# A change to a kernel

A Trainium2 kernel in Tile for eight cores. Each change is traced through the code before it is run; then its result is given, and at the end why.

## The inputs

From the reference program:

~~~python
D_MODEL = 2048
BATCH = 1
SEQ = 256
DEPTH = 1
MIX_WIDTH = D_MODEL
GROUP_WIDTH = MIX_WIDTH // 4
HEAD_DIM = 128
N_HEADS_PER_MIXER = GROUP_WIDTH // HEAD_DIM
CHUNK = 128
SHORT_CONV = 3
CONFORMER_CONV = 31
POOL_WINDOWS = (2, 4, 8, 16)
POOL_GROUP = GROUP_WIDTH // len(POOL_WINDOWS)
D_FF = ((8 * D_MODEL // 3 + 255) // 256) * 256
PLE_DIM = 256
EPS = 1e-6
A_COLS = 2 * GROUP_WIDTH
B_COLS = 3 * GROUP_WIDTH
C_COLS = 2 * GROUP_WIDTH
D_COLS = GROUP_WIDTH
IN_COLS = A_COLS + B_COLS + C_COLS + D_COLS
kernel_name = "hybrid_sgu_conv_conformer_pool_trunk"
_drawn_inputs = setup_float32
def setup_float32(seed: int = 0) -> dict:
    key = jax.random.key(0)
    ks = jax.random.split(key, 24)
    f = jnp.float32
    L, D, G, H, hd = DEPTH, D_MODEL, GROUP_WIDTH, N_HEADS_PER_MIXER, HEAD_DIM
    nrm = lambda k, shape, scale: jax.random.normal(k, shape, f) * scale
    gain = lambda k, shape: 1.0 + 0.05 * jax.random.normal(k, shape, f)
    return {
        "x": jax.random.normal(ks[0], (BATCH, SEQ, D), f),
        "p": jax.random.normal(ks[1], (DEPTH, BATCH, SEQ, PLE_DIM), f),
        "norm_mix_g": gain(ks[2], (L, D)),
        "w_in": nrm(ks[3], (L, D, IN_COLS), D ** -0.5),
        "sgu_ln_g": gain(ks[4], (L, H, hd)),
        "sgu_ln_b": nrm(ks[5], (L, H, hd), 0.02),
        "sgu_w": nrm(ks[6], (L, H, CHUNK, CHUNK), CHUNK ** -0.5),
        "sgu_b": gain(ks[7], (L, H, CHUNK)),
        "sc_conv_w": nrm(ks[8], (L, SHORT_CONV, G), SHORT_CONV ** -0.5),
        "cf_conv_w": nrm(ks[9], (L, CONFORMER_CONV, G), CONFORMER_CONV ** -0.5),
        "cf_conv_b": nrm(ks[10], (L, G), 0.02),
        "cf_ln_g": gain(ks[11], (L, G)),
        "cf_ln_b": nrm(ks[12], (L, G), 0.02),
        "pool_w": nrm(ks[13], (L, len(POOL_WINDOWS), POOL_GROUP, POOL_GROUP), POOL_GROUP ** -0.5),
        "pool_scale": 0.5 + 0.1 * jax.random.normal(ks[14], (L, G), f),
        "w_out": nrm(ks[15], (L, MIX_WIDTH, D), MIX_WIDTH ** -0.5),
        "norm_ffn_g": gain(ks[16], (L, D)),
        "w_gate": nrm(ks[17], (L, D, D_FF), D ** -0.5),
        "w_up": nrm(ks[18], (L, D, D_FF), D ** -0.5),
        "w_down": nrm(ks[19], (L, D_FF, D), D_FF ** -0.5),
        "norm_ple_g": gain(ks[20], (L, D)),
        "w_ple_gate": nrm(ks[21], (L, D, D), D ** -0.5),
        "w_ple_proj": nrm(ks[22], (L, PLE_DIM, D), PLE_DIM ** -0.5),
        "final_norm_g": gain(ks[23], (D,)),
    }
def setup_float32(seed=0):
    import zlib
    import numpy as np
    out = dict(_drawn_inputs(seed))
    spreads = {}
    factors = {'sgu_ln_g': 5.978,
     'sgu_ln_b': 28.433,
     'sgu_b': 4.227,
     'cf_conv_b': 5.047,
     'cf_ln_g': 3.636,
     'cf_ln_b': 8.0,
     'norm_ple_g': 34.316,
     'pool_scale': 3.359,
     'norm_ffn_g': 3.495}
    for name, (base, spread) in spreads.items():
        noise = np.random.default_rng([zlib.crc32(name.encode()), seed]).standard_normal(out[name].shape)
        drawn = base * np.exp(spread * noise) if base else spread * noise
        out[name] = __import__('jax').numpy.asarray(drawn.astype(out[name].dtype))
    for name, factor in factors.items():
        out[name] = (out[name] * factor).astype(out[name].dtype)
    return out
def setup_inputs():
    return {k: jnp.asarray(v).astype(jnp.bfloat16) for k, v in setup_float32(0).items()}
~~~

## The kernel

This version passes the check below. Parts that the changes do not touch are left out, as marked.

~~~python
import concourse.bass as bass
from concourse import mybir
from concourse.masks import make_identity
ALL = ("core_a", "core_b", "hbm")
AB = ("core_a", "core_b")
BF = mybir.dt.bfloat16
F32 = mybir.dt.float32
ACT = mybir.ActivationFunctionType
ALU = mybir.AluOpType
# ... lines 10 to 15 stand in the diff
        "w_in": (None, None, ALL),
        "w_out": (None, None, ALL),
        "w_gate": (None, None, ALL),
        "w_up": (None, None, ALL),
        "w_down": (None, ALL, None),
        "w_ple_gate": (None, None, ALL),
        "w_ple_proj": (None, None, ALL),
        "sgu_ln_g": (None, AB, None),
        "sgu_ln_b": (None, AB, None),
        "sgu_w": (None, AB, None, None),
        "sgu_b": (None, AB, None),
        "sc_conv_w": (None, None, AB),
        "cf_conv_w": (None, None, AB),
# ... lines 29 to 37 left out
def kernel(tc, ins, outs):
    with tc.manual_schedule(engines={ET.PE, ET.Pool, ET.SP, ET.DVE, ET.Activation}):
        body(tc, ins, outs)
def body(tc, ins, outs):
# ... lines 42 to 44 left out
    with tc.sbuf_pool(name="sb", bufs=1) as sb, tc.psum_pool(name="ps", bufs=1) as ps:
        def T(shape, dt, name, tag=None):
            return sb.tile(shape, dt, name=name, tag=tag or name)
        def big():
            return ps.tile([128, 512], F32, name="big", tag="big", bufs=4)
        def sm():
            return ps.tile([128, 512], F32, name="sm", tag="sm", bufs=4)
        zr = T([128, 8, 160], BF, "zr")
        cst = T([128, 8, 6], F32, "cst")
        obd = T([128, 8, 256], BF, "obd")
        oa = T([128, 8, 128], BF, "oa")
        o2 = T([128, 8, 128], BF, "o2")
        y1 = [T([128, 8, 256], BF, f"y1_{n}") for n in range(2)]
        s1 = [T([128, 8, 1], F32, f"s1_{n}") for n in range(2)]
        pr0 = T([128, 8, 256], BF, "pr0")
        pr1 = [T([128, 8, 128], BF, f"pr1_{j}") for j in range(2)]
# ... lines 61 to 69 stand in the diff
                sem_i[0] += 1
                inc = cc.remote_dma_broadcast_einops(dst[:], src, remote_sem=s, **kw)
                cc.wait_inc(s, inc, acquire=[dst[:]])
                return cc.last_trigger
            GATHER = "R p c -> S p R c"
            onesb = T([128, 128], BF, "onesb")
            nc.vector.memset(onesb[:], 1.0)
            ident = T([128, 128], BF, "ident")
            make_identity(nc, ident[:])
            wq = []
            def wload(dst, src, after=None, deep=None):
                i = nc.sync.dma_start(out=dst, in_=src)
                if deep and len(wq) >= deep:
                    tc.add_manual_dep(i.ins, wq[-deep].ins.name, SYNC, reason="pace")
                if after is not None:
                    tc.add_manual_dep(i.ins, after.ins.name, SYNC, reason="gate")
                wq.append(i)
            x = ins["x"][0]
# ... lines 88 to 99 stand in the diff
            nc.scalar.dma_start(out=stk[31:34, :], in_=ins["sc_conv_w"][0])
            sguw = T([128, 128], BF, "sguw")
            nc.scalar.dma_start(out=sguw[:], in_=ins["sgu_w"][0, 0])
            poolw = T([128, 128], BF, "poolw")
            nc.scalar.dma_start(out=poolw[:], in_=ins["pool_w"][0, 0])
            def sload(dst, src):
                nc.gpsimd.dma_start(out=dst, in_=src)
            sload(stv[0:1, :], ins["sgu_ln_g"][0])
            sload(stv[1:2, :], ins["cf_ln_g"][:, :])
            sload(stv[2:3, :], ins["cf_ln_b"][:, :])
            sload(stv[3:4, :], ins["pool_scale"][:, :])
            sload(stv[4:6, :], ins["norm_ffn_g"][0].rearrange("(k p) -> k p", p=128))
            sload(stv[6:8, :], ins["norm_ple_g"][0].rearrange("(k p) -> k p", p=128))
            sgulb = T([1, 128], BF, "sgulb")
            sload(sgulb[:], ins["sgu_ln_b"][0])
            sgub = T([1, 128], BF, "sgub")
            sload(sgub[:], ins["sgu_b"][0])
            cfb = T([1, 128], BF, "cfb")
            sload(cfb[:], ins["cf_conv_b"][:, :])
# ... lines 119 to 142 stand in the diff
            for q in range(4):
                cs = slice(512 * q, 512 * q + 512)
                later.append((wd[:, 0:5, cs], wdn[0:640, cs].rearrange("(k p) c -> p k c", p=128)))
            late = T([128, 8192], BF, "late", "w_in")
            wple = late[:, 0:4096].rearrange("p (k c) -> p k c", k=16)
            parts_ = late[:, 4096:8192].rearrange("p (n s c) -> p n s c", n=2, s=8)
            wp = ins["w_ple_gate"][0].rearrange("(k p) c -> p k c", p=128)
            for q in range(2):
                later.append((wple[:, 8 * q:8 * q + 8, :], wp[:, 8 * q:8 * q + 8, :]))
            gfin = T([128, 256], BF, "gfin")
            later.append((gfin[:], ins["final_norm_g"][:].partition_broadcast(128)))
            def more(count, after=None, deep=None):
                for i in range(count):
                    if later:
# ... lines 157 to 163 stand in the diff
            nc.vector.memset(tab[:, 1:8:2, 0:1], 1.0)
            nc.vector.memset(tab[:, 2:8, 1:2], 1.0)
            nc.vector.memset(tab[:, 4:8, 2:3], 1.0)
# ... lines 167 to 182 stand in the diff
                    nc.tensor.matmul(b[:, 0:128], onesb[:], onesb[:], start=True, stop=True)
            warm(26)
            gp_ = sm()
            nc.tensor.matmul(gp_[:, 0:16], gm[:], ident[0:16, 0:16], start=True, stop=True)
            g_mix = T([128, 16], F32, "g_mix")
            nc.vector.tensor_copy(g_mix[:], gp_[:, 0:16])
            xT = T([128, 16, 256], BF, "xT")
            ssx = T([128, 2], F32, "ssx")
            rx = T([128, 2], F32, "rx")
            rxb = T([128, 256], F32, "rxb")
# ... lines 193 to 216 stand in the diff
            bsgu = T([128, 128], F32, "bsgu")
            pos = T([128, 128], F32, "pos")
            nc.gpsimd.iota(pos[:], pattern=[[1, 128]], base=1, channel_multiplier=0, allow_small_or_imprecise_dtypes=True)
            nc.gpsimd.memset(zs[:, 0:8:2, 0:32], 0.0)
            nc.gpsimd.tensor_copy(identf[:], ident[:])
            def make_diag(eng, a, b):
                eng.tensor_tensor(out=diag[:, a:b, :], in0=ident[:].unsqueeze(1).to_broadcast([128, b - a, 128]), in1=cvw[:, a:b].unsqueeze(2).to_broadcast([128, b - a, 128]), op=ALU.mult)
# ... lines 224 to 291 stand in the diff
            th = T([128, 160], F32, "th")
            nc.scalar.activation(th[:], zr[:, 6, :], ACT.Tanh, scale=0.5)
            guv = T([128, 2, 128], BF, "guv")
            nc.scalar.activation(guv[:, 1, :], zr[:, 1, 32:160], ACT.Gelu_apprx_tanh)
            nc.scalar.activation(guv[:, 0, :], zr[:, 0, 32:160], ACT.Gelu_apprx_tanh)
            hc = T([128, 160], BF, "hc")
# ... lines 298 to 364 stand in the diff
                    nc.tensor.matmul(sp_[:, 0:1], sq[:, 128 * j:128 * j + 128], onesb[:, 0:1], start=(j == 0), stop=(j == 1))
                so = T([128, 1], F32, name)
                nc.vector.tensor_copy(so[:], sp_[:, 0:1])
                return so
            def total_r(parts, name):
# ... lines 370 to 403 stand in the diff
                    nc.scalar.activation(sq[:, js], hps[n][j][:, 0:128], ACT.Square)
                for j in range(2):
                    js = slice(128 * j, 128 * j + 128)
                    nc.vector.tensor_copy(h1[n][:, js], hps[n][j][:, 0:128])
                sqs.append(sq)
# ... lines 409 to 420 stand in the diff
                nc.vector.memset(acts[n][64:128, 5, :], 0.0)
            v2 = lambda ap: ap.rearrange("p (j t) -> p j t", j=2)
            def gate_up(n, g):
                act, rb = acts[n], rbs[n]
                gp = big()
                w = wgu[g]
# ... lines 427 to 439 stand in the diff
                u_ = sb.tile([128, 256], F32, name="ffu", tag="ffu", bufs=2)
                if g < 2:
                    nc.vector.tensor_tensor(out=v2(t_[:]), in0=v2(gp[:, 0:256]), in1=rb2, op=ALU.mult)
                    nc.scalar.activation(s_[:], t_[:], ACT.Silu)
                    nc.vector.tensor_tensor(out=v2(u_[:]), in0=v2(gp[:, 256:512]), in1=rb2, op=ALU.mult)
                    nc.vector.tensor_tensor(out=act[:, 2 * g:2 * g + 2, :], in0=v2(s_[:]), in1=v2(u_[:]), op=ALU.mult)
                else:
                    nc.scalar.activation(u_[0:64, 128:256], gp[64:128, 128:256], ACT.Copy)
                    nc.vector.tensor_tensor(out=t_[:, 0:128], in0=gp[:, 0:128], in1=rb[:], op=ALU.mult)
                    nc.vector.tensor_tensor(out=t_[0:64, 128:256], in0=gp[0:64, 128:256], in1=rb[0:64, :], op=ALU.mult)
                    nc.scalar.activation(s_[:, 0:128], t_[:, 0:128], ACT.Silu)
                    nc.scalar.activation(s_[0:64, 128:256], t_[0:64, 128:256], ACT.Silu)
                    nc.vector.tensor_tensor(out=u_[:, 0:128], in0=gp[:, 256:384], in1=rb[:], op=ALU.mult)
                    nc.vector.tensor_tensor(out=u_[0:64, 128:256], in0=u_[0:64, 128:256], in1=rb[0:64, :], op=ALU.mult)
                    nc.vector.tensor_tensor(out=act[:, 4, :], in0=s_[:, 0:128], in1=u_[:, 0:128], op=ALU.mult)
                    nc.vector.tensor_tensor(out=act[0:64, 5, :], in0=s_[0:64, 128:256], in1=u_[0:64, 128:256], op=ALU.mult)
            def down(n, cts, eng):
                dp = big()
                for c, ct in enumerate(cts):
                    for i, k in enumerate((4, 5, 0, 1, 2, 3)):
                        nc.tensor.matmul(dp[:, 128 * c:128 * c + 128], wd[:, k, 128 * ct:128 * ct + 128], acts[n][:, k, :], start=(i == 0), stop=(i == 5))
                return dp
            def evac(dst, src, i):
                if i % 2 == 0:
                    nc.vector.tensor_copy(dst, src)
                else:
                    nc.scalar.activation(dst, src, ACT.Copy)
            def down0():
                part = parts_[:, 0]
                for q in range(4):
                    dp = down(0, range(4 * q, 4 * q + 4), q)
                    evac(part[:, 2 * q:2 * q + 2, :].rearrange("p a b -> p (a b)"), dp[:], q)
                bcast(pr0, part, rearrange="R p S c -> S p R c")
            def down1(j):
                part = parts_[:, 1].rearrange("p s (j t) -> p j s t", j=2)[:, j]
                for q in range(2):
# ... lines 476 to 481 stand in the diff
                js = slice(128 * j, 128 * j + 128)
                hp = sm()
                for r_ in range(8):
                    src = pr0[:, r_, js] if n == 0 else pr1[j][:, r_, :]
                    nc.tensor.matmul(hp[:, 0:128], ident[:], src, start=(r_ == 0), stop=(r_ == 7))
                nc.vector.scalar_tensor_tensor(out=y2s[n][:, js], in0=hp[:, 0:128], scalar=vec[:, 6 + j:7 + j], in1=h1g[:, n, js], op0=ALU.mult, op1=ALU.add)
                if n == 1:
# ... lines 489 to 498 stand in the diff
                    k = 2 * r_ + j
                    lhs = y20[:, r_, 128 * j:128 * j + 128] if n == 0 else y21[j][:, r_, :]
                    nc.tensor.matmul(gp[:, 0:256], lhs, wple[:, k, :], start=(j == 0 and r_ == 0), stop=(j == 1 and r_ == 7))
# ... lines 502 to 530 stand in the diff
                    gate_up(n, g)
            down0()
            down1(0)
            for j in range(2):
                fold(0, j)
# ... lines 536 to 557 stand in the diff
~~~

## The check

Each version is built for the chip and then run in the instruction-level simulator with its race detector on. The run must end, and the outputs must be finite and agree with the reference within bounds. A version can fail by a data race, a semaphore race, a deadlock, NaN or inf, wrong values, a read of memory that it has not written, or a refusal by the build. The simulator fills memory that was never written with NaN and refuses most reads of bytes that still belong to an earlier tile. Tile gives a tile its slot at its first write; tiles of one tag take their slots in the order in which the code first writes them, while other ready work may be reordered; a deadlock over slots is found when the kernel is built. The race detector takes semaphore waits and drains, with what follows from them, as order. Queue order serves between TensorE's matmuls and transposes, except in the row-tile case below; on another engine it does not order a compute instruction's write after an earlier compute instruction's read, whatever the distance. It also counts as data races, when nothing orders them, two engines on one PSUM bank and 32-partition quadrant, reads included; two matmuls from different row tiles of one tiling mode into one bank and quadrant; and two Pool instructions in which different Q7 cores both read or both write the same 16 partitions, the cores being counted from each operand's start partition. A wait on an engine's compute instruction covers its earlier compute instructions. Most reads of SBUF or PSUM bytes last written under another tensor's name are refused, padding included.

## Change 1, to the kernel above

~~~diff
--- before.py
+++ after.py
@@ -10,6 +10,7 @@
 ET = mybir.EngineType
 EPS = 1e-6
 D = 2048
+SQD = float(D) ** 0.5
 GROUPS = [list(range(8))]
 def input_shard_spec():
     return {
@@ -61,9 +62,10 @@
         y20 = T([128, 8, 256], BF, "y20")
         y21 = [T([128, 8, 128], BF, f"y21_{j}") for j in range(2)]
         s2 = [T([128, 8, 1], F32, f"s2_{n}") for n in range(2)]
-        fo = [T([128, 8, 258], BF, f"fo_{n}") for n in range(2)]
-        shared = [zr, cst, obd, oa, o2, pr0, y20] + y1 + s1 + pr1 + y21 + s2 + fo
-        with tc.collective(replica_groups=GROUPS, shared_outs=[t[:] for t in shared], sems=19) as cc:
+        fo = [T([128, 8, 256], BF, f"fo_{n}") for n in range(2)]
+        s3 = [T([128, 8, 1], F32, f"s3_{n}") for n in range(2)]
+        shared = [zr, cst, obd, oa, o2, pr0, y20] + y1 + s1 + pr1 + y21 + s2 + fo + s3
+        with tc.collective(replica_groups=GROUPS, shared_outs=[t[:] for t in shared], sems=21) as cc:
             sem_i = [0]
             def bcast(dst, src, **kw):
                 s = cc.sems[sem_i[0]]
@@ -88,12 +90,15 @@
             xs = T([128, 2, D], BF, "xs")
             gm = T([16, 128], BF, "gm")
             nc.scalar.dma_start(out=gm[:], in_=ins["norm_mix_g"][0].rearrange("(k p) -> k p", p=128))
-            for n in range(2):
-                wload(xs[:, n, :], x[128 * n:128 * n + 128, :])
+            wload(xs[:, 0, :], x[0:128, :])
             w_in = T([128, 16, 512], BF, "w_in")
             win = ins["w_in"][0].rearrange("(k p) c -> p k c", p=128)
             for q in range(4):
                 wload(w_in[:, 4 * q:4 * q + 4, :], win[:, 4 * q:4 * q + 4, :], deep=3)
+                if q == 0:
+                    wload(xs[:, 1, :], x[128:256, :])
+            junk = T([128, D], BF, "junk")
+            nc.scalar.activation(junk[:, 0:1], onesb[:, 0:1], ACT.Gelu_apprx_tanh)
             stk = T([34, 128], BF, "stk")
             stv = T([8, 128], BF, "stv")
             nc.scalar.dma_start(out=stk[0:31, :], in_=ins["cf_conv_w"][0])
@@ -119,24 +124,25 @@
             pid_sp = nc.sync.partition_id()
             xo = T([128, 2, 256], BF, "xo")
             wload(xo[:], x[:, bass.ds(pid_sp * 256, 256)].rearrange("(n p) c -> p n c", p=128))
-            pn = T([128, 2, 256], BF, "pn")
-            wload(pn[:], ins["p"][0, 0].rearrange("(n p) c -> p n c", p=128))
-            wproj = T([128, 2, 256], BF, "wproj")
-            wload(wproj[:], ins["w_ple_proj"][0].rearrange("(k p) c -> p k c", p=128))
             w_out = T([128, 16, 256], BF, "w_out")
             wo = ins["w_out"][0].rearrange("(k p) c -> p k c", p=128)
-            wload(w_out[:, 8:16, :], wo[:, 8:16, :])
-            wgu = {2: T([128, 16, 448], BF, "wgu2"), 0: T([128, 16, 512], BF, "wgu0"), 1: T([128, 16, 512], BF, "wgu1")}
+            for q in (3, 2, 1):
+                wload(w_out[:, 4 * q:4 * q + 4, :], wo[:, 4 * q:4 * q + 4, :])
+            pn = T([128, 2, 256], BF, "pn")
+            wproj = T([128, 2, 256], BF, "wproj")
+            wgu = {g: T([128, 16, 512], BF, f"wgu{g}") for g in range(3)}
             wg = ins["w_gate"][0].rearrange("(k p) c -> p k c", p=128)
             wu = ins["w_up"][0].rearrange("(k p) c -> p k c", p=128)
             ORDER = (2, 0, 1)
-            later = [(w_out[:, 0:8, :], wo[:, 0:8, :])]
+            later = [(w_out[:, 0:4, :], wo[:, 0:4, :])]
             for g in ORDER:
-                cs = slice(256 * g, min(256 * g + 256, 704))
-                wd_ = cs.stop - cs.start
+                cs = slice(448, 704) if g == 2 else slice(256 * g, 256 * g + 256)
                 for w, off in ((wg, 0), (wu, 256)):
-                    for q in range(2):
-                        later.append((wgu[g][:, 8 * q:8 * q + 8, off:off + wd_], w[:, 8 * q:8 * q + 8, cs]))
+                    for q in range(4):
+                        later.append((wgu[g][:, 4 * q:4 * q + 4, off:off + 256], w[:, 4 * q:4 * q + 4, cs]))
+                if g == 2:
+                    later.append((pn[:], ins["p"][0, 0].rearrange("(n p) c -> p n c", p=128)))
+                    later.append((wproj[:], ins["w_ple_proj"][0].rearrange("(k p) c -> p k c", p=128)))
             wd = T([128, 6, D], BF, "wd")
             wdn = ins["w_down"][0]
             later.append((wd[0:64, 5, :], wdn[640:704, :]))
@@ -157,7 +163,7 @@
                         wload(*later.pop(0), after=after if i == 0 else None, deep=deep)
             onesf = T([128, 128], F32, "onesf")
             nc.vector.memset(onesf[:], 1.0)
-            mhalf = T([128, 8], F32, "mhalf")
+            mhalf = T([128, 2], F32, "mhalf")
             nc.vector.memset(mhalf[:], -0.5)
             tab = T([128, 8, 5], F32, "tab")
             nc.vector.memset(tab[:], 0.0)
@@ -167,16 +173,16 @@
             nc.vector.memset(tab[:, 6:8, 3:4], 1.0)
             for h in range(4):
                 nc.vector.memset(tab[:, 2 * h:2 * h + 2, 4:5], float(2 << h))
-            junk = T([128, D], BF, "junk")
-            nc.scalar.activation(junk[:, 0:1], onesb[:, 0:1], ACT.Gelu_apprx_tanh)
-            def rsqrt(dst, src, scale, n=1):
-                nc.vector.tensor_scalar(dst, src, scale, EPS, op0=ALU.mult, op1=ALU.add)
+            def rsqrt(dst, src, eps, n=1):
+                nc.gpsimd.tensor_scalar(dst, src, eps, None, op0=ALU.add)
                 nc.gpsimd.tensor_tensor(out=dst, in0=dst, in1=mhalf[:, 0:n], op=ALU.pow)
-            def rowcast(dst, col, dg):
-                nc.vector.tensor_scalar(dg[:], identf[:], col, None, op0=ALU.mult)
+            def rowcast(dst, cols):
                 b = sm()
-                nc.tensor.matmul(b[:, 0:128], onesf[:], dg[:], start=True, stop=True)
-                nc.vector.tensor_copy(dst, b[:, 0:128])
+                for i, col in enumerate(cols):
+                    nc.vector.tensor_scalar(dg[i][:], identf[:], col, SQD, op0=ALU.mult, op1=ALU.mult)
+                for i in range(len(cols)):
+                    nc.tensor.matmul(b[:, 128 * i:128 * i + 128], onesf[:], dg[i][:], start=True, stop=True)
+                nc.vector.tensor_copy(dst, b[:, 0:128 * len(cols)])
             def warm(n):
                 b = sm()
                 for _ in range(n):
@@ -193,24 +199,25 @@
             dg = [T([128, 128], F32, f"dg{i}") for i in range(2)]
             identf = T([128, 128], F32, "identf")
             zp = [big() for _ in range(4)]
-            nc.scalar.activation(junk[:], xs[:, 0, :], ACT.Square, accum_out=ssx[:, 0:1])
-            for n, k4 in ((0, 0), (0, 1), (0, 2), (0, 3), (1, 0), (1, 1), (1, 2), (1, 3)):
+            def tpose(n, k4):
                 tp = sm()
                 for k in range(4):
                     kk = 4 * k4 + k
                     nc.tensor.matmul(tp[:, 128 * k:128 * k + 128], xs[:, n, 128 * kk:128 * kk + 128], ident[:], start=True, stop=True)
                 ks = slice(4 * k4, 4 * k4 + 4)
-                if (n, k4) in ((0, 1), (0, 3), (1, 2)):
+                if k4 == 1:
                     for k in range(4):
                         kk = 4 * k4 + k
                         nc.scalar.activation(xT[:, kk, 128 * n:128 * n + 128], tp[:, 128 * k:128 * k + 128], ACT.Copy, scale=g_mix[:, kk:kk + 1])
                 else:
                     nc.vector.tensor_tensor(out=xT[:, ks, 128 * n:128 * n + 128], in0=tp[:].rearrange("p (k t) -> p k t", k=4), in1=g_mix[:, ks].unsqueeze(2).to_broadcast([128, 4, 128]), op=ALU.mult)
-            nc.scalar.activation(junk[:], xs[:, 1, :], ACT.Square, accum_out=ssx[:, 1:2])
+            def zmm(k4, n0, n1):
+                for c in range(4):
+                    for k in range(4 * k4, 4 * k4 + 4):
+                        nc.tensor.matmul(zp[c][:, 128 * n0:128 * n1], w_in[:, k, 128 * c:128 * c + 128], xT[:, k, 128 * n0:128 * n1], start=(k == 0), stop=(k == 15))
             zs = T([128, 8, 160], BF, "zs")
             diag = T([128, 34, 128], BF, "diag")
             vec = T([128, 8], F32, "vec")
-            vech = T([128, 8], F32, "vech")
             cvw = T([128, 34], F32, "cvw")
             wmT = T([128, 128], BF, "wmT")
             rw = T([1, 128], BF, "rw")
@@ -224,68 +231,56 @@
             me = T([128, 5], F32, "me")
             pid_v = nc.vector.partition_id()
             nc.vector.tensor_copy(me[:], tab[:, bass.ds(pid_v, 1), :].rearrange("p a c -> p (a c)"))
+            t0 = T([128, 1], F32, "t0")
+            rcnt = T([128, 128], F32, "rcnt")
             for k4 in range(4):
-                for c in range(4):
-                    for k in range(4 * k4, 4 * k4 + 4):
-                        nc.tensor.matmul(zp[c][:, 0:256], w_in[:, k, 128 * c:128 * c + 128], xT[:, k, :], start=(k == 0), stop=(k == 15))
-                if k4 == 0:
-                    cv_ps = sm()
-                    nc.tensor.matmul(cv_ps[:, 0:34], stk[:], ident[0:34, 0:34], start=True, stop=True)
-                    nc.vector.tensor_scalar(cvw[:, 0:31], cv_ps[:, 0:31], 0.5, None, op0=ALU.mult)
-                    nc.vector.tensor_copy(cvw[:, 31:34], cv_ps[:, 31:34])
-                    wt_ps = sm()
-                    nc.tensor.matmul(wt_ps[:, 0:128], sguw[:], ident[:], start=True, stop=True)
-                    nc.vector.tensor_copy(wmT[:], wt_ps[:, 0:128])
-                    nc.gpsimd.affine_select(out=wmT[:], in_=wmT[:], pattern=[[1, 128]], compare_op=ALU.is_ge, fill=0.0, base=0, channel_multiplier=-1)
-                    make_diag(nc.gpsimd, 31, 34)
-                    make_diag(nc.gpsimd, 23, 27)
-                    make_diag(nc.vector, 0, 12)
-                if k4 == 1:
-                    vp = sm()
-                    nc.tensor.matmul(vp[:, 0:8], stv[:], ident[0:8, 0:8], start=True, stop=True)
-                    nc.vector.tensor_copy(vec[:], vp[:, 0:8])
-                    nc.vector.tensor_scalar(vech[:], vec[:], 0.5, None, op0=ALU.mult)
-                    rsqrt(rx[:], ssx[:], 1.0 / D, 2)
-                    make_diag(nc.gpsimd, 12, 23)
-                    make_diag(nc.vector, 27, 31)
-                if k4 == 2:
-                    for n in range(2):
-                        rowcast(rxb[:, 128 * n:128 * n + 128], rx[:, n:n + 1], dg[n])
-            for c in range(4):
-                nc.vector.tensor_tensor(out=zs[:, 2 * c:2 * c + 2, 32:160], in0=zp[c][:, 0:256].rearrange("p (n t) -> p n t", n=2), in1=rxb[:].rearrange("p (n t) -> p n t", n=2), op=ALU.mult)
-                nc.scalar.activation(zs[:, 2 * c + 1, 0:32], zs[:, 2 * c, 128:160], ACT.Copy)
-            tz = bcast(zr, zs[:], rearrange="R p S t -> S p R t")
-            more(1, after=tz)
-            nc.gpsimd.memset(wd[64:128, 5, :], 0.0)
-            t0 = T([128, 1], F32, "t0")
+                tpose(0, k4)
+            nc.scalar.activation(junk[:], xs[:, 0, :], ACT.Square, accum_out=ssx[:, 0:1])
+            warm(6)
+            zmm(0, 0, 1)
+            for k4 in range(4):
+                tpose(1, k4)
+            nc.scalar.activation(junk[:], xs[:, 1, :], ACT.Square, accum_out=ssx[:, 1:2])
+            zmm(0, 1, 2)
+            cv_ps = sm()
+            nc.tensor.matmul(cv_ps[:, 0:34], stk[:], ident[0:34, 0:34], start=True, stop=True)
+            nc.vector.tensor_scalar(cvw[:, 0:31], cv_ps[:, 0:31], 0.5, None, op0=ALU.mult)
+            nc.vector.tensor_copy(cvw[:, 31:34], cv_ps[:, 31:34])
+            wt_ps = sm()
+            nc.tensor.matmul(wt_ps[:, 0:128], sguw[:], ident[:], start=True, stop=True)
+            nc.vector.tensor_copy(wmT[:], wt_ps[:, 0:128])
+            nc.gpsimd.affine_select(out=wmT[:], in_=wmT[:], pattern=[[1, 128]], compare_op=ALU.is_ge, fill=0.0, base=0, channel_multiplier=-1)
+            make_diag(nc.gpsimd, 31, 34)
+            make_diag(nc.vector, 0, 8)
             nc.vector.tensor_scalar(t0[:], me[:, 0:1], 128.0, None, op0=ALU.mult)
-            rcnt = T([128, 128], F32, "rcnt")
             nc.vector.tensor_scalar(rcnt[:], pos[:], t0[:, 0:1], me[:, 4:5], op0=ALU.add, op1=ALU.min)
             nc.vector.reciprocal(rcnt[:], rcnt[:])
+            zmm(1, 0, 2)
             rw_ps = sm()
             nc.tensor.matmul(rw_ps[0:1, 0:128], onesb[:, 0:1], wmT[:], start=True, stop=True)
             nc.scalar.activation(rw[:], rw_ps[0:1, 0:128], ACT.Copy)
+            vp = sm()
+            nc.tensor.matmul(vp[:, 0:8], stv[:], ident[0:8, 0:8], start=True, stop=True)
+            nc.scalar.activation(vec[:], vp[:, 0:8], ACT.Copy)
+            rsqrt(rx[:], ssx[:], EPS * D, 2)
+            make_diag(nc.gpsimd, 14, 31)
+            make_diag(nc.vector, 8, 14)
+            zmm(2, 0, 2)
+            rowcast(rxb[:], [rx[:, 0:1], rx[:, 1:2]])
             bs_ps = sm()
             nc.tensor.matmul(bs_ps[:, 0:128], sgulb[:], rw[:], start=True, stop=False)
             nc.tensor.matmul(bs_ps[:, 0:128], onesb[0:1, :], sgub[:], start=False, stop=True)
             nc.scalar.activation(bsgu[:], bs_ps[:, 0:128], ACT.Copy)
-            latef = T([128, 8, 256], F32, "latef", "xT")
-            h1 = [latef[:, n] for n in range(2)]
-            pph = [latef[:, 2 + n] for n in range(2)]
-            h2 = [latef[:, 4 + n] for n in range(2)]
-            h3 = [latef[:, 6 + n] for n in range(2)]
-            pT = T([128, 2, 256], BF, "pT")
-            for n in range(2):
-                tp = sm()
-                for k in range(2):
-                    nc.tensor.matmul(tp[:, 128 * k:128 * k + 128], pn[:, n, 128 * k:128 * k + 128], ident[:], start=True, stop=True)
-                nc.vector.tensor_copy(pT[:, :, 128 * n:128 * n + 128], tp[:, 0:256].rearrange("p (k t) -> p k t", k=2))
-            for n in range(2):
-                tp = sm()
-                for k in range(2):
-                    nc.tensor.matmul(tp[:, 0:256], pT[:, k, 128 * n:128 * n + 128], wproj[:, k, :], start=(k == 0), stop=(k == 1))
-                nc.scalar.activation(pph[n], tp[:, 0:256], ACT.Copy, scale=0.5)
-            warm(6)
+            zmm(3, 0, 2)
+            for c in range(4):
+                zi = nc.vector.tensor_tensor(out=zs[:, 2 * c:2 * c + 2, 32:160], in0=zp[c][:, 0:256].rearrange("p (n t) -> p n t", n=2), in1=rxb[:].rearrange("p (n t) -> p n t", n=2), op=ALU.mult)
+                nc.scalar.activation(zs[:, 2 * c + 1, 0:32], zs[:, 2 * c, 128:160], ACT.Copy)
+                if c == 2:
+                    gz = zi
+            bcast(zr, zs[:], rearrange="R p S t -> S p R t")
+            more(5, after=gz)
+            nc.gpsimd.memset(wd[64:128, 5, :], 0.0)
+            warm(12)
             obds = T([128, 256], BF, "obds")
             oas = T([128, 128], BF, "oas")
             os2 = T([128, 128], BF, "os2")
@@ -298,67 +293,86 @@
             nc.vector.tensor_tensor(out=hc[:], in0=zr[:, 4, :], in1=zr[:, 2, :], op=ALU.mult)
             hh = T([128, 160], BF, "hh")
             hhi = nc.vector.scalar_tensor_tensor(out=hh[:], in0=th[:], scalar=1.0, in1=zr[:, 5, :], op0=ALU.add, op1=ALU.mult)
-            more(1, after=hhi)
+            more(3, after=hhi)
+            nc.scalar.activation(junk[:, 0:1], onesb[:, 0:1], ACT.Silu)
             scp = sm()
             for j in range(3):
                 nc.tensor.matmul(scp[:, 0:128], diag[:, 31 + j, :], hc[:, 30 + j:158 + j], start=(j == 0), stop=(j == 2))
             vt = sm()
             nc.tensor.matmul(vt[:, 0:128], guv[:, 1, :], ident[:], start=True, stop=True)
             cp = sm()
-            for j in range(31):
-                nc.tensor.matmul(cp[:, 0:128], hh[:, 2 + j:130 + j], diag[:, j, :], start=(j == 0), stop=False)
-            nc.tensor.matmul(cp[:, 0:128], onesb[0:1, :], cfb[:], start=False, stop=True)
+            def conv(a, b):
+                for j in range(a, b):
+                    nc.tensor.matmul(cp[:, 0:128], hh[:, 2 + j:130 + j], diag[:, j, :], start=(j == 0), stop=False)
+            conv(0, 26)
             d = zr[:, 7, :]
             pa = T([128, 160], F32, "pa")
             pb = T([128, 160], F32, "pb")
             pc = T([128, 128], F32, "pc")
             pz = T([128, 128], BF, "pz")
-            nc.vector.tensor_tensor(out=pa[:, 1:160], in0=d[:, 1:160], in1=d[:, 0:159], op=ALU.add)
+            nc.gpsimd.tensor_tensor(out=pa[:, 1:160], in0=d[:, 1:160], in1=d[:, 0:159], op=ALU.add)
             vst6 = T([128, 6], F32, "vst6")
             vmv = T([128, 2], F32, "vmv")
             vr = T([128, 1], F32, "vr")
+            nc.vector.scalar_tensor_tensor(out=pb[:, 3:160], in0=pa[:, 1:158], scalar=me[:, 1:2], in1=pa[:, 3:160], op0=ALU.mult, op1=ALU.add)
             nc.vector.bn_stats(out=vst6[:], in_=vt[:, 0:128])
-            nc.vector.scalar_tensor_tensor(out=pb[:, 3:160], in0=pa[:, 1:158], scalar=me[:, 1:2], in1=pa[:, 3:160], op0=ALU.mult, op1=ALU.add)
+            nc.vector.scalar_tensor_tensor(out=pa[:, 7:160], in0=pb[:, 3:156], scalar=me[:, 2:3], in1=pb[:, 7:160], op0=ALU.mult, op1=ALU.add)
             nc.vector.bn_aggr(out=vmv[:], in_=vst6[:])
-            nc.vector.scalar_tensor_tensor(out=pa[:, 7:160], in0=pb[:, 3:156], scalar=me[:, 2:3], in1=pb[:, 7:160], op0=ALU.mult, op1=ALU.add)
-            rsqrt(vr[:], vmv[:, 1:2], 1.0)
+            rsqrt(vr[:], vmv[:, 1:2], EPS)
+            nc.vector.tensor_tensor(out=obds[:, 0:128], in0=scp[:, 0:128], in1=zr[:, 3, 32:160], op=ALU.mult)
             nc.vector.scalar_tensor_tensor(out=pb[:, 15:160], in0=pa[:, 7:152], scalar=me[:, 3:4], in1=pa[:, 15:160], op0=ALU.mult, op1=ALU.add)
-            nc.vector.tensor_tensor(out=obds[:, 0:128], in0=scp[:, 0:128], in1=zr[:, 3, 32:160], op=ALU.mult)
-            nc.vector.tensor_tensor(out=pc[:], in0=pb[:, 32:160], in1=rcnt[:], op=ALU.mult)
+            nc.gpsimd.tensor_tensor(out=pc[:], in0=pb[:, 32:160], in1=rcnt[:], op=ALU.mult)
+            nc.gpsimd.tensor_tensor(out=pz[:], in0=pc[:], in1=d[:, 32:160], op=ALU.subtract)
             vh = T([128, 128], BF, "vh")
             nc.vector.tensor_scalar(vh[:], vt[:, 0:128], vmv[:, 0:1], vr[:, 0:1], op0=ALU.subtract, op1=ALU.mult)
-            nc.vector.tensor_tensor(out=pz[:], in0=pc[:], in1=d[:, 32:160], op=ALU.subtract)
             spp = sm()
             nc.tensor.matmul(spp[:, 0:128], vh[:], wmT[:], start=True, stop=True)
-            pp = vt
-            nc.tensor.matmul(pp[:, 128:256], poolw[:], pz[:], start=True, stop=True)
-            nc.scalar.activation(obds[:, 128:256], pp[:, 128:256], ACT.Copy, scale=vec[:, 3:4])
+            pp = sm()
+            nc.tensor.matmul(pp[:, 0:128], poolw[:], pz[:], start=True, stop=True)
+            conv(26, 31)
+            nc.tensor.matmul(cp[:, 0:128], onesb[0:1, :], cfb[:], start=False, stop=True)
+            nc.scalar.activation(obds[:, 128:256], pp[:, 0:128], ACT.Copy, scale=vec[:, 3:4])
+            bcast(obd, obds[:], repeat=GATHER)
             st6 = T([128, 6], F32, "st6")
             nc.vector.bn_stats(out=st6[:], in_=cp[:, 0:128])
             bcast(cst, st6[:], repeat=GATHER)
-            bcast(obd, obds[:], repeat=GATHER)
             sp2 = T([128, 128], F32, "sp2")
             nc.vector.scalar_tensor_tensor(out=sp2[:], in0=spp[:, 0:128], scalar=vec[:, 0:1], in1=bsgu[:], op0=ALU.mult, op1=ALU.add)
             nc.vector.tensor_tensor(out=oas[:], in0=sp2[:], in1=guv[:, 0, :], op=ALU.mult)
-            t = bcast(oa, oas[:], repeat=GATHER)
-            more(1, after=t)
+            bcast(oa, oas[:], repeat=GATHER)
+            latef = T([128, 8, 256], F32, "latef", "xT")
+            h1 = [latef[:, n] for n in range(2)]
+            pph = [latef[:, 2 + n] for n in range(2)]
+            h2 = [latef[:, 4 + n] for n in range(2)]
+            h3 = [latef[:, 6 + n] for n in range(2)]
+            hps = [[big(), big()] for n in range(2)]
+            def xadd(n):
+                for j in range(2):
+                    nc.tensor.matmul(hps[n][j][:, 0:128], xo[:, n, 128 * j:128 * j + 128], ident[:], start=True, stop=False)
+            def omm(n, src, ks, base):
+                for j in range(2):
+                    for k in ks:
+                        gi = base(k)
+                        nc.tensor.matmul(hps[n][j][:, 0:128], w_out[:, k, 128 * j:128 * j + 128], src[:, 2 * (k % 4) + n, 128 * gi:128 * gi + 128], start=False, stop=(k == 11))
+            BDK = (4, 5, 6, 7, 12, 13, 14, 15)
+            for n in range(2):
+                xadd(n)
+            warm(4)
+            omm(0, obd, BDK, lambda k: 0 if k < 8 else 1)
             cm = T([128, 2], F32, "cm")
             nc.vector.bn_aggr(out=cm[:], in_=cst[:].rearrange("p (h n) c -> p n h c", n=2)[:, bass.ds(pid_v % 2, 1)].rearrange("p n h c -> p (n h) c"))
             cr = T([128, 1], F32, "cr")
-            rsqrt(cr[:], cm[:, 1:2], 1.0)
+            rsqrt(cr[:], cm[:, 1:2], EPS)
             ch = T([128, 128], BF, "ch")
-            nc.vector.tensor_scalar(ch[:], cp[:, 0:128], cm[:, 0:1], cr[:, 0:1], op0=ALU.subtract, op1=ALU.mult)
-            warm(16)
+            gc = nc.vector.tensor_scalar(ch[:], cp[:, 0:128], cm[:, 0:1], cr[:, 0:1], op0=ALU.subtract, op1=ALU.mult)
             chp = sm()
             nc.tensor.matmul(chp[:, 0:128], ch[:], ident[:], start=True, stop=True)
-            cth = T([128, 128], F32, "cth")
-            nc.scalar.activation(cth[:], chp[:, 0:128], ACT.Tanh, scale=vech[:, 1:2], bias=vech[:, 2:3])
-            cy = T([128, 128], F32, "cy")
-            nc.vector.tensor_scalar(cy[:], chp[:, 0:128], vech[:, 1:2], vech[:, 2:3], op0=ALU.mult, op1=ALU.add)
-            nc.vector.scalar_tensor_tensor(out=os2[:], in0=cth[:], scalar=1.0, in1=cy[:], op0=ALU.add, op1=ALU.mult)
-            t = bcast(o2, os2[:], repeat=GATHER)
-            more(2, after=t)
-            nc.scalar.activation(junk[:, 0:1], onesb[:, 0:1], ACT.Silu)
+            nc.scalar.activation(os2[:], chp[:, 0:128], ACT.Silu, scale=vec[:, 1:2], bias=vec[:, 2:3])
+            bcast(o2, os2[:], repeat=GATHER)
+            more(2, after=gc)
+            omm(1, obd, BDK, lambda k: 0 if k < 8 else 1)
+            for n in range(2):
+                omm(n, oa, range(4), lambda k: 0)
             def sumsq(sq, name):
                 sp_ = sm()
                 for j in range(2):
@@ -370,34 +384,20 @@
                 tot = T([128, 1], F32, name + "t")
                 nc.vector.tensor_reduce(out=tot[:], in_=parts, axis=mybir.AxisListType.X, op=ALU.add)
                 r = T([128, 1], F32, name + "r")
-                rsqrt(r[:], tot[:], 1.0 / D)
+                rsqrt(r[:], tot[:], EPS * D)
                 return r
-            hps = [[big(), big()] for n in range(2)]
-            for n in range(2):
-                for j in range(2):
-                    hs = hps[n][j][:, 0:128]
-                    nc.tensor.matmul(hs, xo[:, n, 128 * j:128 * j + 128], ident[:], start=True, stop=False)
-                    for k in (4, 5, 6, 7, 12, 13, 14, 15):
-                        gi = 0 if k < 8 else 1
-                        nc.tensor.matmul(hs, w_out[:, k, 128 * j:128 * j + 128], obd[:, 2 * (k % 4) + n, 128 * gi:128 * gi + 128], start=False, stop=False)
-            for n in range(2):
-                for j in range(2):
-                    hs = hps[n][j][:, 0:128]
-                    for k in range(4):
-                        nc.tensor.matmul(hs, w_out[:, k, 128 * j:128 * j + 128], oa[:, 2 * k + n, :], start=False, stop=False)
             h1g = T([128, 2, 256], F32, "h1g")
             mid = T([128, 8, 256], BF, "mid", "xs")
             sqs = []
             for n in range(2):
-                for j in range(2):
-                    hs = hps[n][j][:, 0:128]
-                    for k in range(8, 12):
-                        nc.tensor.matmul(hs, w_out[:, k, 128 * j:128 * j + 128], o2[:, 2 * (k % 4) + n, :], start=False, stop=(k == 11))
+                omm(n, o2, range(8, 12), lambda k: 0)
                 y1s = mid[:, n]
                 for j in range(2):
                     js = slice(128 * j, 128 * j + 128)
-                    nc.vector.tensor_scalar(y1s[:, js], hps[n][j][:, 0:128], vec[:, 4 + j:5 + j], None, op0=ALU.mult)
-                t = bcast(y1[n], y1s, repeat=GATHER)
+                    yi = nc.vector.tensor_scalar(y1s[:, js], hps[n][j][:, 0:128], vec[:, 4 + j:5 + j], None, op0=ALU.mult)
+                bcast(y1[n], y1s, repeat=GATHER)
+                if n == 0:
+                    more(2, after=yi)
                 sq = mid[:, 2 + n]
                 for j in range(2):
                     js = slice(128 * j, 128 * j + 128)
@@ -409,12 +409,23 @@
             for n in range(2):
                 so = sumsq(sqs[n], f"as{n}")
                 t = bcast(s1[n], so[:], repeat=GATHER)
-            more(100, after=t, deep=3)
-            nc.vector.tensor_copy(wgu[2][:, :, 192:256], wgu[2][:, :, 384:448])
+            more(100, after=t, deep=4)
+            nc.vector.tensor_copy(wgu[2][:, :, 256:320], wgu[2][:, :, 448:512])
             for n in range(2):
                 for j in range(2):
                     js = slice(128 * j, 128 * j + 128)
                     nc.vector.tensor_scalar(h1g[:, n, js], h1[n][:, js], vec[:, 6 + j:7 + j], None, op0=ALU.mult)
+            pT = T([128, 2, 256], BF, "pT")
+            for n in range(2):
+                tp = sm()
+                for k in range(2):
+                    nc.tensor.matmul(tp[:, 128 * k:128 * k + 128], pn[:, n, 128 * k:128 * k + 128], ident[:], start=True, stop=True)
+                nc.vector.tensor_copy(pT[:, :, 128 * n:128 * n + 128], tp[:, 0:256].rearrange("p (k t) -> p k t", k=2))
+            for n in range(2):
+                tp = sm()
+                for k in range(2):
+                    nc.tensor.matmul(tp[:, 0:256], pT[:, k, 128 * n:128 * n + 128], wproj[:, k, :], start=(k == 0), stop=(k == 1))
+                nc.scalar.activation(pph[n], tp[:, 0:256], ACT.Copy, scale=0.5)
             acts = [T([128, 6, 128], BF, f"act{n}") for n in range(2)]
             rbs = [T([128, 128], F32, f"rb{n}") for n in range(2)]
             for n in range(2):
@@ -427,13 +438,13 @@
                 if g < 2:
                     cols = [w[:, :, 128 * c:128 * c + 128] for c in range(4)]
                 else:
-                    cols = [w[:, :, 128 * c:128 * c + 128] for c in range(3)]
+                    cols = [w[:, :, c:c + 128] for c in (64, 192, 320)]
                 for c, wc in enumerate(cols):
                     for k in range(16):
                         nc.tensor.matmul(gp[:, 128 * c:128 * c + 128], wc[:, k], y1[n][:, k // 2, 128 * (k % 2):128 * (k % 2) + 128], start=(k == 0), stop=(k == 15))
                 if g == ORDER[0]:
                     r = total_r(s1[n][:, :, 0], f"f{n}")
-                    rowcast(rb[:], r[:, 0:1], dg[n])
+                    rowcast(rb[:], [r[:, 0:1]])
                 rb2 = rb[:].unsqueeze(1).to_broadcast([128, 2, 128])
                 t_ = sb.tile([128, 256], F32, name="fft", tag="fft", bufs=2)
                 s_ = sb.tile([128, 256], F32, name="ffs", tag="ffs", bufs=2)
@@ -476,6 +487,8 @@
                     dp = down(1, [2 * s + j for s in range(4 * q, 4 * q + 4)], q)
                     evac(part[:, 4 * q:4 * q + 4, :], dp[:].rearrange("p (s t) -> p s t", s=4), q)
                 bcast(pr1[j], part, rearrange="R p S c -> S p R c")
+            h2g = [T([128, 256], F32, f"h2g{n}") for n in range(2)]
+            pphg = [T([128, 256], F32, f"pphg{n}") for n in range(2)]
             y2s = [mid[:, 4 + n] for n in range(2)]
             sq2 = [mid[:, 6 + n] for n in range(2)]
             def fold(n, j):
@@ -489,10 +502,18 @@
                     bcast(y21[j], y2s[1][:, js], repeat=GATHER)
                 nc.vector.tensor_tensor(out=h2[n][:, js], in0=hp[:, 0:128], in1=h1[n][:, js], op=ALU.add)
                 nc.scalar.activation(sq2[n][:, js], h2[n][:, js], ACT.Square)
+            h2p = [[T([128, 256], BF, f"h2p{n}{i}") for i in range(2)] for n in range(2)]
+            def h2_split(n, j):
+                js = slice(128 * j, 128 * j + 128)
+                hi, lo = h2p[n]
+                nc.scalar.activation(hi[:, js], h2[n][:, js], ACT.Copy)
+                nc.vector.tensor_tensor(out=lo[:, js], in0=h2[n][:, js], in1=hi[:, js], op=ALU.subtract)
             def h2_t(n):
                 h2t = sm()
                 for j in range(2):
-                    nc.tensor.matmul(h2t[:, 128 * j:128 * j + 128], h2[n][:, 128 * j:128 * j + 128], identf[:], start=True, stop=True)
+                    js = slice(128 * j, 128 * j + 128)
+                    for i in range(2):
+                        nc.tensor.matmul(h2t[:, js], h2p[n][i][:, js], ident[:], start=(i == 0), stop=(i == 1))
                 return h2t
             def ple_mm(n, gp, j):
                 for r_ in range(8):
@@ -502,29 +523,31 @@
             def ple_r(n):
                 r = total_r(s2[n][:, :, 0], f"p{n}")
                 rh = T([128, 1], F32, f"rh{n}")
-                nc.vector.tensor_scalar(rh[:], r[:], 0.5, None, op0=ALU.mult)
+                nc.vector.tensor_scalar(rh[:], r[:], 0.5 * SQD, None, op0=ALU.mult)
                 return rh
+            def ple_pre(n, h2t):
+                nc.vector.tensor_tensor(out=h2g[n][:], in0=h2t[:, 0:256], in1=gfin[:], op=ALU.mult)
             def ple_out(n, gp, h2t, rh):
                 pt = T([128, 256], F32, f"pt{n}")
                 nc.scalar.activation(pt[:], gp[:, 0:256], ACT.Tanh, scale=rh[:, 0:1])
                 ph = T([128, 256], F32, f"ph{n}")
-                nc.vector.scalar_tensor_tensor(out=ph[:], in0=pt[:], scalar=1.0, in1=pph[n], op0=ALU.add, op1=ALU.mult)
-                nc.vector.tensor_tensor(out=h3[n], in0=h2t[:, 0:256], in1=ph[:], op=ALU.add)
-                fs = T([128, 258], BF, f"fs{n}")
+                fs = T([128, 256], BF, f"fs{n}")
                 fq = T([128, 1], F32, f"fq{n}")
+                nc.vector.scalar_tensor_tensor(out=ph[:], in0=pt[:], scalar=1.0, in1=pphg[n][:], op0=ALU.add, op1=ALU.mult)
+                nc.vector.tensor_tensor(out=fs[:], in0=h2g[n][:], in1=ph[:], op=ALU.add)
+                bcast(fo[n], fs[:], repeat=GATHER)
+                nc.vector.scalar_tensor_tensor(out=pt[:], in0=pt[:], scalar=1.0, in1=pph[n], op0=ALU.add, op1=ALU.mult)
+                nc.vector.tensor_tensor(out=h3[n], in0=h2t[:, 0:256], in1=pt[:], op=ALU.add)
                 nc.scalar.activation(junk[:, 0:256], h3[n], ACT.Square, accum_out=fq[:])
-                nc.vector.tensor_tensor(out=fs[:, 0:256], in0=h3[n], in1=gfin[:], op=ALU.mult)
-                nc.vector.tensor_copy(fs[:, 256:257], fq[:])
-                nc.vector.tensor_tensor(out=fs[:, 257:258], in0=fq[:], in1=fs[:, 256:257], op=ALU.subtract)
-                bcast(fo[n], fs[:], repeat=GATHER)
+                bcast(s3[n], fq[:], repeat=GATHER)
             fins = T([128, 2, 8, 256], BF, "fins", "diag")
             def final(n):
-                parts = T([128, 16], F32, f"fp{n}")
-                nc.vector.tensor_copy(parts[:].rearrange("p (r c) -> p r c", r=8), fo[n][:, :, 256:258])
-                r = total_r(parts[:], f"o{n}")
+                r = total_r(s3[n][:, :, 0], f"o{n}")
+                rs = T([128, 1], F32, f"rs{n}")
+                nc.gpsimd.tensor_scalar(rs[:], r[:], SQD, None, op0=ALU.mult)
                 fin = fins[:, n]
-                nc.vector.tensor_scalar(fin[:, 0:5, :], fo[n][:, 0:5, 0:256], r[:, 0:1], None, op0=ALU.mult)
-                nc.scalar.activation(fin[:, 5:8, :], fo[n][:, 5:8, 0:256], ACT.Copy, scale=r[:, 0:1])
+                nc.vector.tensor_scalar(fin[:, 0:5, :], fo[n][:, 0:5, :], r[:, 0:1], SQD, op0=ALU.mult, op1=ALU.mult)
+                nc.scalar.activation(fin[:, 5:8, :], fo[n][:, 5:8, :], ACT.Copy, scale=rs[:, 0:1])
                 nc.sync.dma_start(out=out[0, 128 * n:128 * n + 128, :], in_=fin.rearrange("p r c -> p (r c)"))
             for g in ORDER:
                 for n in range(2):
@@ -536,22 +559,30 @@
             bcast(y20, y2s[0], repeat=GATHER)
             so = sumsq(sq2[0], "bs0")
             bcast(s2[0], so[:], repeat=GATHER)
+            for j in range(2):
+                h2_split(0, j)
+            for n in range(2):
+                nc.gpsimd.tensor_tensor(out=pphg[n][:], in0=pph[n], in1=gfin[:], op=ALU.mult)
             down1(1)
+            rh0 = ple_r(0)
+            fold(1, 0)
             h2t0 = h2_t(0)
+            ple_pre(0, h2t0)
             gp0 = sm()
             ple_mm(0, gp0, 0)
+            fold(1, 1)
             ple_mm(0, gp0, 1)
-            rh0 = ple_r(0)
-            ple_out(0, gp0, h2t0, rh0)
-            fold(1, 0)
-            final(0)
-            fold(1, 1)
             so = sumsq(sq2[1], "bs1")
             bcast(s2[1], so[:], repeat=GATHER)
+            for j in range(2):
+                h2_split(1, j)
             h2t1 = h2_t(1)
             gp1 = sm()
+            ple_out(0, gp0, h2t0, rh0)
+            rh1 = ple_r(1)
+            ple_pre(1, h2t1)
             ple_mm(1, gp1, 0)
             ple_mm(1, gp1, 1)
-            rh1 = ple_r(1)
             ple_out(1, gp1, h2t1, rh1)
+            final(0)
             final(1)
~~~

### Trace

1. Hunks in order.
- `SQD` is a new constant, sqrt(2048).
- `fo` shrinks from 258 to 256 columns; `s3` (two tiles) joins `shared`; `sems` goes from 19 to 21.
- The `xs` and `w_in` loads are interleaved; `junk` and its Gelu warm-up move up.
- `w_out` is loaded in quarters, `wgu[2]` becomes 512 wide, and `pn`/`wproj` move into `later`.
- `mhalf` narrows to 2; `rsqrt` moves wholly to Pool; `rowcast` takes a list of columns and writes up to 256 columns of one `sm` bank.
- The transposes become `tpose(n, k4)`, and the input product becomes `zmm(k4, n0, n1)` on the four `big` banks `zp`.
- The small preparations are reordered between `zmm` calls; `vech` is removed; the `more` gates change.
- The mixer section moves work to Pool, splits the convolution 26 + 5, uses Silu for `os2`, and starts `hps` earlier through `xadd`/`omm`.
- `pT`/`pph` move after `more(100)`; the `wgu[2]` copy and column offsets change.
- The tail adds `h2g`, `pphg`, `h2p`, `s3`, `rs` and reorders the folds.

2. Semaphores. Broadcasts are `zr`, `obd`, `cst`, `oa`, `o2` (5), `y1` (2), `s1` (2), `pr0` (1), `pr1` (2), `y20` (1), `y21` (2), `s2` (2), `fo` (2), `s3` (2). The sum is 21, which is `sems=21`. Each call takes its own index, so no two share one.

3. Normalisation scale. `rsqrt(rx[:], ssx[:], EPS * D, 2)` gives (sum + EPS·D)^-0.5, and `SQD` times that is (sum/D + EPS)^-0.5. `rowcast` multiplies by `SQD`, `ple_r` by `0.5 * SQD`, and `final` by `SQD` on DVE and through `rs` on ACT. The layer norms pass plain `EPS` with a variance. `mhalf[:, 0:n]` needs n at most 2, as allocated. The Pool operands are SBUF tiles over all 128 partitions, so each core rereads its own partitions. The scales agree.

4. `wgu[2]`. `cs = slice(448, 704)` puts gate columns 448..703 at 0:256 and up columns 448..703 at 256:512. The copy moves 448:512 (up 640..703) to 256:320. Offset 64 then gives gate 512..639; offset 192 gives gate 640..703 followed by up 640..703; offset 320 gives up 512..639. This matches the `else` branch, which reads `gp[64:128, 128:256]` as up. The overwritten columns are up 448..511, which belong to g = 1 and are not used here.

5. Is `pn` loaded before `pT` reads it? The `later` order is `w_out` 0:4, four gate quarters, four up quarters, `pn`, `wproj`: positions 0 to 10. The gated calls `more(5)`, `more(3)`, `more(2)`, `more(2)` issue 12 entries. Both loads precede `pT` in the code, and Tile supplies the dependency.

6. `zmm` by hand. The code runs `zmm(0, 0, 1)`, then `zmm(0, 1, 2)`, then `zmm(1, 0, 2)`, `zmm(2, 0, 2)`, `zmm(3, 0, 2)`. The matmul is `nc.tensor.matmul(zp[c][:, 128 * n0:128 * n1], ..., start=(k == 0), stop=(k == 15))`. Each `zp[c]` is a `[128, 512]` F32 tile, 2048 bytes per partition, which is one whole bank.
- First call, c = 0: k = 0 has `start=True` on columns 0:128, clearing the bank's bits and setting those of 0:128. k = 1, 2, 3 accumulate there. The group is open, because `stop` only comes at k = 15.
- Second call, c = 0: k = 0 has `start=True` on columns 128:256 of the same bank, all four quadrants.

Question: does that second start touch columns 0:128? The Trainium skill's PSUM page says that a `first_mm` matmul clears the written bits over the whole 2 KiB bank on the quadrants it writes, whichever bytes it addresses, and leaves the data. Columns 0:128 therefore keep their partial sums with bits clear; k = 0..3 set only the bits of 128:256.

7. Following it on. `zmm(1, 0, 2)`, c = 0, k = 4 writes columns 0:256 with `start=False`. On 128:256 the bit is set, so the product is added. On 0:128 the bit is clear, so the product overwrites the sum of k = 0..3 and sets the bit. k = 5..15 then accumulate normally. The same holds for c = 1, 2 and 3, since each bank receives both starts. At the end tokens 0..127 hold the sum over k = 4..15 only, 1536 of 2048 contraction rows, while tokens 128..255 hold all of it.

8. Does anything order or reset this differently? `tc.manual_schedule` lists PE, and the skill states that TensorE matmuls start and complete in program order. Even if the two starts were exchanged, one half would lose its bits before its next matmul. Between them PE issues `tpose` and the Square-independent matmuls on `sm` banks, which do not restore bits of `zp`. No engine other than TensorE can change them. The fault holds on every schedule. It raises no error by the skill's account: the numbers are simply wrong.

9. Reach. `zs[:, 2 * c:2 * c + 2, 32:160]` takes both halves times `rxb`, so `zs` of the n = 0 blocks lacks a quarter of the contraction on every core. With unit-scale `w_in` products this is an error of about half the standard deviation of z, and it feeds all four mixers. All values stay finite.

10. Are other shared banks hit the same way? `rowcast` starts two groups in one bank, but each is one complete matmul, so clearing bits leaves finished data intact. `h2_t` finishes both parts of j = 0 before starting j = 1. `hps[n][j]` has one bank each, with one start in `xadd` and `start=False` after it. `cp` holds one group across `conv(0, 26)`, `conv(26, 31)` and the bias, with nothing else in its bank. Only `zp` interleaves open groups.

11. Slots, since a deadlock would be met at the build. `scp`, `vt`, `cp`, `spp` fill the four `sm` slots; `pp` needs one freed, and `scp` is last read by the `obds[:, 0:128]` product, which precedes `vh` on DVE and needs nothing from `pp`. `chp` depends on `ch`, the last read of `cp`, anyway. `hps` reuses the `zp` banks after the four `zs` products. In the tail, `h2t1` may wait for `ple_out(0)` to release `h2t0`; `ple_out(0)` needs `gp0`, `rh0` and `pphg[0]`, none of which depends on `h2t1`. `gp1` is first written after `ple_out(0)` in code order. No cycle appears.

12. New reads. `h2p`, `h2g` and `pphg` are written in full before use: `h2_split(n, j)` for both j precedes `h2_t(n)`, `pphg` is built from `pph` on Pool, and `ple_pre` precedes `ple_out`. `latef` under tag `xT` is first written after the last `zmm`. The Pool operands `pa`, `pc`, `pz`, `rs` are all in SBUF, never PSUM.

13. Weighing. The only fault found is the second start in each `zp` bank, which drops k = 0..3 for tokens 0..127. is certain, finite and, by the skill's account, silent. The forecast is that the run ends and the outputs miss the reference by more than the bounds.

Verdict before the run: it gives wrong values (chance of passing: 4 in 100).

### Result

The version was refused by the build.

~~~text
ValueError: Not enough space for pool "sb" with 212.0625 kb per partition, max_allocated=0 in MemoryType.SB. There was 207.8740234375 kb per partition left
Pool allocated at kernel.py:54
~~~

## Trying a fix

Pool `sb` asks for 212.0625 kb per partition and 207.874 are left: 4.19 kb too many. The change adds 2 kb by widening `wgu[2]` from 448 to 512 columns, and 2 kb each with `h2g`, `pphg` and `h2p`; dropping `cth` and `cy` returns 1. A repair must free over 4.19 kb. The tags `fft`, `ffu` and `ffs` each hold two 1 kb slots, idle after the last `gate_up`, before the first write of `h2g`, `pphg` and `h2p`. Sharing them frees 6 kb, keeps the change's data flow, and reuses no broadcast source. Steps 6 and 7 hold too: the second start in each `zp` bank loses k = 0..3. With the start only for `n0 == 0`, columns 128:256 find clear bits and overwrite.

~~~diff
--- before.py
+++ after.py
@@ -215,5 +215,5 @@
                 for c in range(4):
                     for k in range(4 * k4, 4 * k4 + 4):
-                        nc.tensor.matmul(zp[c][:, 128 * n0:128 * n1], w_in[:, k, 128 * c:128 * c + 128], xT[:, k, 128 * n0:128 * n1], start=(k == 0), stop=(k == 15))
+                        nc.tensor.matmul(zp[c][:, 128 * n0:128 * n1], w_in[:, k, 128 * c:128 * c + 128], xT[:, k, 128 * n0:128 * n1], start=(k == 0 and n0 == 0), stop=(k == 15))
             zs = T([128, 8, 160], BF, "zs")
             diag = T([128, 34, 128], BF, "diag")
@@ -488,6 +488,6 @@
                     evac(part[:, 4 * q:4 * q + 4, :], dp[:].rearrange("p (s t) -> p s t", s=4), q)
                 bcast(pr1[j], part, rearrange="R p S c -> S p R c")
-            h2g = [T([128, 256], F32, f"h2g{n}") for n in range(2)]
-            pphg = [T([128, 256], F32, f"pphg{n}") for n in range(2)]
+            h2g = [sb.tile([128, 256], F32, name=f"h2g{n}", tag="fft", bufs=2) for n in range(2)]
+            pphg = [sb.tile([128, 256], F32, name=f"pphg{n}", tag="ffu", bufs=2) for n in range(2)]
             y2s = [mid[:, 4 + n] for n in range(2)]
             sq2 = [mid[:, 6 + n] for n in range(2)]
@@ -503,5 +503,6 @@
                 nc.vector.tensor_tensor(out=h2[n][:, js], in0=hp[:, 0:128], in1=h1[n][:, js], op=ALU.add)
                 nc.scalar.activation(sq2[n][:, js], h2[n][:, js], ACT.Square)
-            h2p = [[T([128, 256], BF, f"h2p{n}{i}") for i in range(2)] for n in range(2)]
+            h2q = [sb.tile([128, 2, 256], BF, name=f"h2q{n}", tag="ffs", bufs=2) for n in range(2)]
+            h2p = [[h2q[n][:, i] for i in range(2)] for n in range(2)]
             def h2_split(n, j):
                 js = slice(128 * j, 128 * j + 128)
~~~

The pool should come to about 206.06 kb against 207.87. The shared slots are released by `gate_up`, which needs nothing from the tail, so no cycle over slots arises, and each part of a new tile is written before it is read. Each `zp` bank now has one start, followed by overwrites and additions over all sixteen k. The remaining risk is a fault further on that the refused build hid, such as a race or a rounding beyond the bounds. Chance of passing: 80 in 100.

The patched version passed the check.

The run confirms that the pool fits and that the outputs agree; the patched version was not run on a chip. The smaller pool cures the refusal. What it gives up is freedom of order: the first writes of `h2g`, `pphg` and `h2p` now wait for `gate_up`'s last tiles. The `zmm` hunk rests on the PSUM rule; no run tested it alone, so its need is not proven by a run.

## Why change 1 failed

Every `T(...)` without a second tag takes its own space in the `bufs=1` pool; a shared tag costs its largest tile once, times its own `bufs`. With sizes rounded up to 32 bytes, the printed tiles sum to 217152 bytes, against 212863 allowed. The kernel before the change sums to 210144, which fits. The rule for `zp` is the Trainium skill's, on its PSUM page: a start clears a whole bank's written bits on the quadrants written. Before the change each bank got one start, over columns 0:256.

On a chip. The build refuses this version, so no program exists and nothing reaches a chip.

The trace in hindsight. No step added up space. Step 1 listed `wgu[2]` at 512 columns, `h2g`, `pphg` and `h2p`, but step 11 dealt only with PSUM slots and deadlock, and step 12 only with writes before reads and with Pool operands lying in SBUF. That the new tiles would fit was assumed. The Trainium skill's SBUF page puts trn2 at about 208 KiB usable, so the sum over the printed shapes and tags could be formed and compared beforehand.

Step 13 found the second start alone and missed the lack of space; its forecast that the run ends is therefore false, and the verdict of wrong values was never put to a run. The fault of steps 6 to 9 follows from the skill's PSUM rule. The patched version mends it together with the space, so its pass fits that reading without testing it separately. The other counts, such as 21 semaphores and 12 queued loads, recount correctly.

To carry over. When a change adds or widens tiles in an SBUF pool, sum every tag's largest tile with its padding, times the tag's own `bufs` where it sets one and the pool's `bufs` otherwise, over the pools that are open together, and compare the total with the usable space, about 208 KiB on trn2.
